# A change to a kernel

A Trainium2 kernel in raw Bass. Each change is traced through the code before it is run; then its result is given, and at the end why.

## The inputs

From the reference program:

~~~python
D_MODEL = 1024
BATCH = 1
SEQ = 2048
DEPTH = 2
DEC_BATCH = 8
DEC_SEQ = 8
PAST_LEN = 8192
PAGE_SIZE = 128
N_EVEN = (DEPTH + 1) // 2
N_ODD = DEPTH // 2
HEAD_DIM = 64
H_FOX = 8
H_RET = 8
FOX_W = H_FOX * HEAD_DIM
RET_W = H_RET * HEAD_DIM
MIX_W = FOX_W + RET_W
EVEN_IN = 3 * FOX_W + H_FOX + 3 * RET_W + MIX_W
EVEN_SPLITS = [FOX_W, 2 * FOX_W, 3 * FOX_W, 3 * FOX_W + H_FOX, 3 * FOX_W + H_FOX + RET_W, 3 * FOX_W + H_FOX + 2 * RET_W, 3 * FOX_W + H_FOX + 3 * RET_W]
Q_BLOCK = 128
RET_CHUNK = 128
ROPE_BASE = 10000.0
LRU_W = D_MODEL
LRU_BLOCKS = 8
LRU_BW = LRU_W // LRU_BLOCKS
CONV_W = 4
LRU_C = 8.0
PLE_DIM = 256
NORM_EPS = 1e-6
NEG_INF = -1e30
kernel_name = 'fox_retention_rglru_hybrid_step'
F32 = jnp.float32
~~~

The reference program's inputs, by name, type and shape:

~~~text
x_prompt: float32 [1, 2048, 1024]
x_sample: float32 [8, 8, 1024]
cache_fox_k: float32 [1, 640, 128, 8, 64]
cache_fox_v: float32 [1, 640, 128, 8, 64]
cache_fox_logf: float32 [1, 640, 128, 8]
page_table: int32 [8, 64]
state_ret: float32 [1, 8, 8, 64, 64]
state_lru_h: float32 [1, 8, 1024]
state_lru_conv: float32 [1, 8, 3, 1024]
p_prompt: float32 [2, 1, 2048, 256]
p_sample: float32 [2, 8, 8, 256]
norm_w: float32 [2, 1024]
w_in_even: float32 [1, 1024, 4104]
b_forget: float32 [1, 8]
ret_gn_w: float32 [1, 512]
w_out_even: float32 [1, 1024, 1024]
w_in_odd: float32 [1, 1024, 2048]
conv_w: float32 [1, 4, 1024]
conv_b: float32 [1, 1024]
gate_r_w: float32 [1, 8, 128, 128]
gate_r_b: float32 [1, 1024]
gate_i_w: float32 [1, 8, 128, 128]
gate_i_b: float32 [1, 1024]
lru_lambda: float32 [1, 1024]
w_out_odd: float32 [1, 1024, 1024]
ple_proj: float32 [2, 256, 1024]
ple_norm_w: float32 [2, 1024]
ple_gate_w: float32 [2, 1024, 1024]
final_norm_w: float32 [1024]
~~~

## The kernel

This version passes the check below. Parts that the changes do not touch are left out, as marked.

~~~python
from contextlib import ExitStack
import numpy as np
import concourse.bass as bass
from concourse import mybir
F32 = mybir.dt.float32
F32R = mybir.dt.float32r
I32 = mybir.dt.int32
ACT = mybir.ActivationFunctionType
ALU = mybir.AluOpType
AX = mybir.AxisListType
P = 128
D = 1024
KC = D // P
SEQ = 2048
NB, NS = 8, 8
ROWS = NB * NS
# ... lines 17 to 24 left out
PAGE = 128
# ... lines 26 to 29 left out
    def __init__(self, sem, per=1, ahead=None):
        self.sem, self.per, self.ahead = sem, per, LEAD * per if ahead is None else ahead
    def at(self, t, j=None):
        j = self.per - 1 if j is None else j
        value = t * self.per + j + (self.ahead + 1)
        assert (value if isinstance(value, int) else value.min_val) > 0, (self.sem, t, j)
        return self.sem, value
def lead(eng, *counts):
    for c in counts:
        eng.sem_inc(c.sem, c.ahead)
class Phase:
# ... lines 41 to 46 left out
    def sb(self, name, shape, dt=F32):
        return self.ctx.enter_context(self.nc.sbuf_tensor(f"{self.name}_{name}", shape, dt))
    def ps(self, name, shape, dt=F32):
        return self.ctx.enter_context(self.nc.psum_tensor(f"{self.name}_{name}", shape, dt))
    def sem(self, name):
        self.sems.append(self.nc.alloc_semaphore(f"{self.name}_{name}"))
# ... lines 53 to 55 left out
def each_tile(eng, step, tiles=T, unroll=2, peel=3):
# ... lines 57 to 59 left out
        for par in range(2):
# ... lines 61 to 72 left out
    def __init__(self, ph, pieces, bufs, more=()):
# ... lines 74 to 94 left out
def in_proj(nc, io, half):
    with ExitStack() as ctx:
        ph = Phase(nc, ctx, f"in{half}")
# ... lines 98 to 154 left out
        def _(sp):
            for s in u_stored + z_stored:
                sp.sem_inc(s, 16)
# ... lines 158 to 201 left out
        def _(act):
            lead(act, sumsq, rms, hi_cut, *[evac[g] for g in by_act])
            def norm(t, i, par):
# ... lines 205 to 214 left out
            def step(t, i, par):
                if first and not static(t + 1, LAST):
                    norm(t + 1, i + par, 1 - par)
# ... lines 218 to 223 left out
            if first:
                norm(0, 0, 0)
# ... lines 226 to 231 left out
        def _(dve):
            lead(dve, mean, rstd, xn_made, lo_cut, products, *[evac[g] for g in range(GN) if g not in by_act])
            def norm(t, i, par):
# ... lines 235 to 262 left out
            def step(t, i, par):
                if first and not static(t + 1, LAST):
                    norm(t + 1, i + par, 1 - par)
# ... lines 266 to 279 left out
            if first:
                dve.wait_ge(consts_in, 48)
                norm(0, 0, 0)
# ... lines 283 to 288 left out
        def _(pe):
            lead(pe, turned, z_done)
            def turn(t):
# ... lines 292 to 310 left out
            def step(t, i, par):
# ... lines 312 to 317 left out
                if first and not static(t + 1, LAST):
                    turn(t + 1)
                group(t, par, 2)
                group(t, par, 3)
            if first:
                pe.wait_ge(consts_in, 48)
                turn(0)
            each_tile(pe, step)
def forget_gates(nc, io):
    with ExitStack() as ctx:
        ph = Phase(nc, ctx, "forget")
# ... lines 329 to 334 left out
        before = ph.sb("before", [P, P])
# ... lines 336 to 339 left out
        ps_n = ph.ps("ps_n", [P, P])
# ... lines 341 to 359 left out
        def _(dve):
# ... lines 361 to 367 left out
            dve.tensor_tensor_scan(before[:, :], consts[:, 3, :], total[:, :], 0.0, ALU.mult, ALU.add).then_inc(step_done, 1)
            dve.wait_ge(step_done, 4)
            dve.tensor_tensor(total[:, :], total[:, :], before[:, :], ALU.subtract).then_inc(step_done, 1)
# ... lines 371 to 373 left out
            dve.tensor_copy(cut[:, 0, :], ps_n[:, :]).then_inc(step_done, 1)
            dve.wait_ge(step_done, 7)
            dve.tensor_tensor(cut[:, 1, :], ps_n[:, :], cut[:, 0, :].bitcast(F32), ALU.subtract).then_inc(step_done, 1)
# ... lines 377 to 384 left out
        def _(pe):
# ... lines 386 to 391 left out
            pe.transpose(ps_n[:, :], neg[:, :], consts[:, 0, :]).then_inc(pe_done, 1)
def past_gates_and_sample_retention(nc, io):
    with ExitStack() as ctx:
        ph = Phase(nc, ctx, "prep")
        NP = io["n_pages"]
# ... lines 397 to 399 left out
        keep = ph.sb("keep", [P, H, PAGE])
# ... lines 401 to 454 left out
        def _(sp):
# ... lines 456 to 458 left out
            sp.dma_start(keep[:, :, :], io["head_keep"]).then_inc(tables_in, 16)
# ... lines 460 to 550 left out
        def _(dve):
            def sums_behind(r):
# ... lines 553 to 556 left out
                dve.tensor_tensor_scan(incl[:, x].rearrange("p h k -> p (h k)"), keep[:, :, :].rearrange("p h k -> p (h k)"),
# ... lines 558 to 570 left out
            dve.wait_ge(scored, 1)
            dve.tensor_tensor(sc[:, :, :], ps_s[0:ROWS, :].rearrange("p (h r) -> p h r", h=H), dec[:, :, :], ALU.mult).then_inc(masked, 1)
            def spread_v(h):
                if h >= 2:
                    dve.wait_ge(updated, h - 1)
                dve.tensor_tensor(v_spread[:, h % 2], nat[:, 2, h * HD:(h + 1) * HD].unsqueeze(1).broadcast_to([ROWS, NB, HD]),
                                  spread[:, :, :], ALU.mult).then_inc(spread_made, 1)
            spread_v(0)
            sums_behind(2)
            sums_behind(3)
            for h in range(H):
                if h + 1 < H:
                    spread_v(h + 1)
                if h >= 2:
                    dve.wait_ge(new_stored[h % 2], 16 * (h // 2))
                dve.wait_ge(updated, h + 1)
                dve.scalar_tensor_tensor(out=new[:, h % 2], in0=state[:, :, h, :], scalar=float(io["gamma_new"][h]),
                                         in1=ps_u[0:HD, h % 2, :].rearrange("p (b e) -> p b e", b=NB), op0=ALU.mult,
                                         op1=ALU.add).then_inc(added, 1)
def attention(nc, io):
    with ExitStack() as ctx:
        ph = Phase(nc, ctx, "att")
        GQ = SEQ // G
        B4 = G // P
        steps = sum(B4 * (g + 1) for g in range(GQ))
        MROW = 96
        NP = io["n_pages"]
        PAIRS = H // 2
        R = 2 * NS
        KG = G // PAGE
        NKG = NP // KG
        NVC = NKG // 2
# ... lines 603 to 645 stand in the diff
                out.append((0.0, "s_place"))
            if v:
                out.append((0.0, "s_exp_new"))
            for n in range(NKG):
                c, y = n // 2, n % 2
# ... lines 651 to 681 stand in the diff
                out += [(0.2, "s_weigh_new"), (0.1, "s_move")]
            if k:
                out += [(1.0, "s_score", NKG - 1), (0.3, "s_keep", NVC - 1)]
            if v:
                out += [(0.3, "s_moved"), (0.6, "s_pick")]
            if k:
                out += [(0.6, "s_top", NVC - 1), (0.4, "s_negate")]
            if v:
                out += [(0.4, "s_share"), (0.6, "s_rows")]
            if k:
# ... lines 692 to 715 stand in the diff
        nat = ph.sb("fox_natural", [P, 2, PT, HD])
        q_a = ph.sb("fox_q_a", [P, 2, SEQ], F32R)
        q_b = ph.sb("fox_q_b", [P, 2, SEQ], F32R)
        k_a = ph.sb("fox_k_a", [P, 2, SEQ], F32R)
# ... lines 720 to 726 stand in the diff
        inv = ph.sb("fox_inv", [P, B4])
        out_sb = ph.sb("fox_out", [P, PT, HD])
        pages = ph.sb("samp_pages", [1, NB * NP], I32)
        turned_qk = ph.sb("samp_turned_qk", [P, 2, PAIRS, ROWS])
        q_bd = ph.sb("samp_q_diagonal", [P, 2, 2, PAIRS, 2 * R])
        k_cur = ph.sb("samp_k_current", [P, 2, PAIRS, NS])
        sel = ph.sb("samp_sel", [4 * H, P])
        sel_new = ph.sb("samp_sel_new", [H, P])
        sel_r = ph.sb("samp_sel_r", [4 * H, P], F32R)
        causal = ph.sb("samp_causal", [P, NS])
        own = ph.sb("samp_own_half", [P, 2, 2, HD])
        swap = ph.sb("samp_swap", [P, P])
        keep = ph.sb("samp_keep", [H, ROWS])
        lf_t = ph.sb("samp_lf_t", [H, ROWS])
        cum_new = ph.sb("samp_cum_new", [H, ROWS])
        bias_new = ph.sb("samp_bias_new", [P, NB, NS])
        k_ring = ph.sb("samp_k_ring", [P, 2, KG, W])
        v_ring = ph.sb("samp_v_ring", [P, KG, 2, W])
        v_new = ph.sb("samp_v_new", [NS, 2, W])
        rel = ph.sb("samp_rel", [4 * H, 2, G], F32R)
        kt = ph.sb("samp_kt", [P, 2, PAIRS, G])
        sc = ph.sb("samp_scores", [P, WIDE])
        sc_new = ph.sb("samp_scores_new", [P, 2, NS])
        tops = ph.sb("samp_tops", [P, 2, NVC + 1])
        top_s = ph.sb("samp_top", [P, 2])
        stats = ph.sb("samp_stats", [P, 2, 2])
        prob_s = ph.sb("samp_prob", [P, 2, G])
        prob_new = ph.sb("samp_prob_new", [P, NS])
        sums = ph.sb("samp_sums", [P, NVC + 1])
        prob_t = ph.sb("samp_prob_t", [P, 2, KG * P + R])
        prob_new_t = ph.sb("samp_prob_new_t", [NS, P])
        moved = ph.sb("samp_moved", [P, 2, 2])
# ... lines 759 to 761 left out
        whole = ph.sb("samp_whole", [P, 2])
# ... lines 763 to 768 left out
        ps_n = ph.ps("fox_ps_n", [P, G])
# ... lines 770 to 783 left out
        looked = ph.count("looked", steps)
        look_masked = ph.count("look_masked", PT)
        maxed = ph.count("maxed", steps)
        topped = ph.count("topped", GQ)
        top_high = ph.count("top_high", GQ)
        top_low = ph.count("top_low", GQ)
        top_turned = ph.count("top_turned", GQ)
        scored = ph.count("scored", steps)
        score_masked = ph.count("score_masked", PT)
        exped = ph.count("exped", steps, 4)
        weighed = ph.count("weighed", steps, 4)
        o_copied = ph.count("o_copied", GQ)
        o_turned = ph.count("o_turned", GQ)
        inverted = ph.count("inverted", GQ)
        normed = ph.count("normed", GQ)
        turned = ph.count("turned", 2 * GQ)
        high_kept = ph.count("high_kept", 2 * GQ)
        low_kept = ph.count("low_kept", 2 * GQ)
        doubled = ph.count("doubled", 2 * GQ)
        x_read = ph.sem("odd_bank_read")
# ... lines 804 to 822 left out
        s_kept = ph.count("s_kept", NVC)
        s_maxed = ph.count("s_maxed", NVC)
# ... lines 825 to 829 left out
        s_exped = ph.count("s_exped", NVC)
        flipped = ph.count("s_flipped", NVC)
        flip_kept = ph.count("s_flip_kept", NVC)
        s_weighed = ph.count("s_weighed", 2 * NVC, 4)
# ... lines 834 to 842 left out
        def x_free(t, u):
            return x_read, t * XU + (XU + u)
        def run(handlers):
            def one(t, i, par, listed):
                for kind, *rest in listed:
                    if kind in handlers:
                        handlers[kind](t, i, par, *rest)
            def step(t, i, par):
                one(t, i, par, events[static(t, H - 2)])
            return one, step
# ... lines 853 to 864 left out
        def _(sp):
            sp.sem_inc(stored, 16)
            for n, (dst, name) in enumerate([(ident, "identity"), (mask, "causal_bias"), (mask_t, "causal_bias_t")]):
                sp.dma_start(dst[:, :], io[name]).then_inc(consts_in, 16)
            for dst, src in [(pages[:, :], io["page_row"]),
                             (nat_s[:, 0, :], io["fq"][LAST, 0:ROWS, :]), (nat_s[:, 1, :], io["fk"][LAST, 0:ROWS, :]),
                             (sel[:, :], io["slab_rows"]), (sel_new[:, :], io["slab_heads"]), (causal[:, :], io["causal_slab"]),
                             (own[:, :, :, :], io["own_half"]), (keep[:, :], io["batch_keep"]), (swap[:, :], io["slab_swap"])]:
                sp.dma_start(dst, src).then_inc(s_consts_in, 16)
            def load_page(b, j, p):
                page = sp.value_load(pages[0:1, bass.ds(b * NP + j * KG + p, 1)], min_val=0, max_val=io["n_pool"] - 1)
                sp.dma_start(k_ring[:, j % 2, p, :], row(io["cache_k"], page)).then_inc(kp_in[j % 2][p], 16)
# ... lines 877 to 896 left out
            def s_turn(t, i, par, n, p):
# ... lines 898 to 902 left out
            def s_score(t, i, par, n):
                b = t + 1
                if n % 2 == 0 or (static(b, NB - 2) and n // 2 + 2 >= NVC):
                    return
                sp.wait_ge(*s_scored.at(b, n))
                if n // 2 + 2 < NVC:
                    load_bias(b, n // 2 + 2)
                else:
                    load_bias(b + 1, n // 2 + 2 - NVC)
            one, step = run({"s_turn": s_turn, "s_score": s_score})
            one(-1, -1, 1, opening)
# ... lines 914 to 932 left out
        def _(pool):
            lead(pool, doubled)
            set_rows(pool, 1, pool_set)
            def load_pages(b, c, y):
                for p in range(2 * y, 2 * y + 2):
                    for g in range(2):
                        page = pool.value_load(pages[0:1, bass.ds(b * NP + c * VC + g * KG + p, 1)], min_val=0, max_val=io["n_pool"] - 1)
                        pool.dma_start(v_ring[:, p, g, :], row(io["cache_v"], page)).then_inc(vp_in[y], 16)
# ... lines 941 to 943 left out
            def turn(t, i, par, dt, j, u):
# ... lines 945 to 948 left out
                pool.sem_inc(pool_passed, 1)
# ... lines 950 to 954 left out
            def s_weigh(t, i, par, c, y):
                if last_head(t) and c + 1 >= NVC:
                    return
                pool.wait_ge(*s_weighed.at(t, 2 * c + y))
                if c + 1 < NVC:
# ... lines 960 to 967 left out
            one, step = run({"turn": turn, "s_weigh": s_weigh, "s_exp_new": s_exp_new})
            one(-1, -1, 1, opening)
            each_tile(pool, step, H, peel=2)
        @block.scalar
        def _(act):
            lead(act, exped, o_copied, high_kept, placed, k_even, s_kept, s_exped, new_exped, shared)
            act.sem_inc(x_read, OPEN)
# ... lines 975 to 982 left out
            def top_keep(t, i, par, dt, g, u):
                t, i, par = ahead(t, i, par, dt)
                act.wait_ge(*top_turned.at(t, g))
                act.copy(q_b[MROW:MROW + 2, par, g * G:(g + 1) * G], ps_x[0:2, :]).then_inc(x_read, 1)
            def exps(t, i, par, g, s, kt):
                r = max(kt - B4 * g, 0) * P
                act.wait_ge(*(score_masked.at(t, kt) if kt >= B4 * g else scored.at(t, s)))
                act.wait_ge(*(weighed.at(t, s - 4) if s >= 4 else weighed.at(t - 1, s - 4 + steps)))
                act.activation(prob[:, s % 4, r:G], ps_k[:, s % 2, r:G], ACT.Exp).then_inc(exped.sem, 1)
            def copy_out(t, i, par, g):
                act.wait_ge(*weighed.at(t, sum(B4 * (x + 1) for x in range(g + 1)) - 1))
                act.wait_ge(*(o_turned.at(t, g - 1) if g else o_turned.at(t - 1)))
                act.copy(o_t[:, :], ps_o[0:HD + 1, :]).then_inc(o_copied.sem, 1)
            def turn(t, i, par, dt, j, u):
# ... lines 997 to 1000 left out
            def s_place(t, i, par):
# ... lines 1002 to 1005 left out
                    for g in range(2):
                        at = g * R + half * NS
                        act.copy(q_bd[rows, bpar, g, :, at:at + NS], turned_qk[rows, 0, :, bass.ds(b * NS, NS)])
                act.copy(k_cur[:, bpar, :, :], turned_qk[:, 1, :, bass.ds(b * NS, NS)]).then_inc(placed.sem, 1)
            def s_turn(t, i, par, n, p):
                if p % 2:
                    return
                b = t + 1
                act.wait_ge(*s_turned.at(b, n * KG + p))
                if p == 0:
                    act.wait_ge(*s_scored.at(b, n - 2))
                act.copy(kt[:, n % 2, :, p * PAGE:(p + 1) * PAGE], ps_t[:, :].rearrange("p (a k) -> p a k", a=PAIRS)).then_inc(k_even.sem, 1)
            def s_keep(t, i, par, c):
                b = t + 1
                act.wait_ge(*s_scored.at(b, 2 * c + 1))
                act.wait_ge(*s_exped.at(b - 1, c))
                act.copy(sc[:, c * G:(c + 1) * G], ps_s[:, :]).then_inc(s_kept.sem, 1)
            def s_exp(t, i, par, dt, c):
                t, i, par = ahead(t, i, par, dt)
                if c == 0:
                    act.wait_ge(*negated.at(t))
                    act.wait_ge(*s_kept.at(t))
                    act.wait_ge(*totalled.at(t - 1))
                act.wait_ge(*flipped.at(t, c - 2))
                act.activation(prob_s[:, c % 2, :], sc[:, c * G:(c + 1) * G], ACT.Exp,
                               bias=stats[:, par, 0:1], accum_out=sums[:, c:c + 1]).then_inc(s_exped.sem, 1)
            def s_exp_new(t, i, par):
                act.wait_ge(*new_biased.at(t))
                act.wait_ge(*new_flipped.at(t - 1))
                act.activation(prob_new[:, :], sc_new[:, par, :], ACT.Exp, bias=stats[:, par, 0:1],
                               accum_out=sums[:, NVC:NVC + 1]).then_inc(new_exped.sem, 1)
            def s_share(t, i, par):
# ... lines 1038 to 1048 stand in the diff
            lead(dve, look_masked, maxed, topped, top_high, top_low, score_masked, inverted, normed, low_kept,
                 k_odd, s_maxed, new_biased, new_maxed, s_topped, negated, flip_kept, new_kept, totalled, closing, out_kept)
            dve.memset(v[:, :, :, HD:HD + 1], 1.0).then_inc(ones_set, 1)
            set_rows(dve, 0, rows_set)
            dve.memset(q_bd[:, :, :, :, :], 0.0)
            dve.memset(prob_t[:, :, KG * P:], 0.0).then_inc(bd_zeroed, 1)
            dve.wait_ge(s_consts_in, 9 * 16)
            dve.wait_ge(set_pe, 3)
            dve.tensor_copy(lf_t[:, :], ps_v[0:H, 0, 0:ROWS]).then_inc(setup, 1)
            dve.wait_ge(setup, 1)
            dve.tensor_tensor_scan(cum_new[:, :], keep[:, :], lf_t[:, :], 0.0, ALU.mult, ALU.add).then_inc(setup, 1)
            dve.wait_ge(set_pe, 4)
            dve.tensor_tensor(bias_new[:, :, :], causal[:, :].unsqueeze(1).broadcast_to([P, NB, NS]),
                              ps_v[:, 0, 0:ROWS].rearrange("p (b s) -> p b s", b=NB), ALU.subtract).then_inc(setup, 1)
            dve.wait_ge(consts_in, 48)
            def look(t, i, par, dt, g, b, c, n):
                t, i, par = ahead(t, i, par, dt)
                w = G if c < g else (b % B4 + 1) * P
                dve.wait_ge(*looked.at(t, n))
# ... lines 1068 to 1078 stand in the diff
                dve.wait_ge(*top_high.at(t, g))
                dve.scalar_tensor_tensor(out=neg_top[:, :, 1], in0=top[:, :], scalar=-1.0, in1=neg_top[:, :, 0].bitcast(F32),
                                         op0=ALU.mult, op1=ALU.subtract).then_inc(top_low.sem, 1)
            def mask_score(t, i, par, g, s, kt):
                if kt >= B4 * g:
                    r = (kt - B4 * g) * P
                    dve.wait_ge(*scored.at(t, s))
                    dve.tensor_tensor(ps_k[:, s % 2, r:r + P], ps_k[:, s % 2, r:r + P], mask_t[:, :], ALU.add).then_inc(score_masked.sem, 1)
            def norm(t, i, par, g, u):
                x = ps_x[:, :].rearrange("p (b n) -> p b n", b=B4)
                dve.wait_ge(*o_turned.at(t, g))
                dve.reciprocal(inv[:, :], x[:, :, HD]).then_inc(inverted.sem, 1)
                dve.wait_ge(*inverted.at(t, g))
                if g == 0:
                    dve.wait_ge(stored, 16 * (t + 1))
                dve.tensor_tensor(out_sb[:, g * B4:(g + 1) * B4, :], x[:, :, 0:HD],
                                  inv[:, :].unsqueeze(2).broadcast_to([P, B4, HD]), ALU.mult).then_inc(normed.sem, 1)
                dve.wait_ge(*normed.at(t, g))
                dve.sem_inc(x_read, 1)
            def turn(t, i, par, dt, j, u):
                t, i, par = ahead(t, i, par, dt)
                c = slice((j // 2) * G, (j // 2 + 1) * G)
                dve.wait_ge(*high_kept.at(t, j))
                dst = q_a[HD:P, par, c] if j % 2 == 0 else k_b[0:HD, par, c]
                high = (q_a if j % 2 == 0 else k_a)[0:HD, par, c].bitcast(F32)
                dve.tensor_tensor(dst, ps_x[0:HD, :], high, ALU.subtract).then_inc(low_kept.sem, 1)
                dve.wait_ge(*low_kept.at(t, j))
                dve.sem_inc(x_read, 1)
            def s_turn(t, i, par, n, p):
                if p % 2 == 0:
                    return
                b = t + 1
# ... lines 1111 to 1113 left out
                dve.tensor_copy(kt[:, n % 2, :, p * PAGE:(p + 1) * PAGE], ps_t[:, :].rearrange("p (a k) -> p a k", a=PAIRS)).then_inc(k_odd.sem, 1)
            def s_top(t, i, par, c):
                dve.wait_ge(*s_kept.at(t + 1, c))
                dve.tensor_reduce(tops[:, 1 - par, c:c + 1], sc[:, c * G:(c + 1) * G], AX.X, ALU.max).then_inc(s_maxed.sem, 1)
            def s_flip(t, i, par, c):
# ... lines 1119 to 1121 left out
            def s_bias_new(t, i, par):
# ... lines 1123 to 1129 left out
                dve.tensor_reduce(tops[:, bpar, NVC:NVC + 1], sc_new[:, bpar, :], AX.X, ALU.max).then_inc(new_maxed.sem, 1)
            def s_negate(t, i, par):
# ... lines 1132 to 1134 left out
                dve.tensor_reduce(top_s[:, bpar:bpar + 1], tops[:, bpar, :], AX.X, ALU.max).then_inc(s_topped.sem, 1)
# ... lines 1136 to 1141 left out
                dve.wait_ge(*new_weighed.at(t - 1))
                dve.tensor_copy(prob_new_t[:, :], flip_at).then_inc(new_kept.sem, 1)
            def s_total(t, i, par):
                dve.wait_ge(*new_exped.at(t))
                dve.wait_ge(*s_exped.at(t))
                dve.wait_ge(*stat_moved.at(t - 2))
                dve.tensor_reduce(stats[:, par, 1:2], sums[:, :], AX.X, ALU.add).then_inc(totalled.sem, 1)
            def s_moved(t, i, par):
                dve.wait_ge(*stat_moved.at(t))
                dve.wait_ge(*closing.at(t - 1, 8))
                dve.tensor_copy(moved[:, 0, :], stats[:, par, :])
                dve.tensor_copy(moved[:, 1, :], stat_at).then_inc(closing.sem, 1)
                dve.wait_ge(*closing.at(t, 0))
                dve.tensor_reduce(least[:, :], moved[:, :, 0], AX.X, ALU.min).then_inc(closing.sem, 1)
            def s_pick(t, i, par):
                dve.wait_ge(*new_weighed.at(t))
                dve.tensor_tensor(masked[:, :, :, :].rearrange("p g n d -> p (g n d)"), ps_v[:, 0:2, :].rearrange("p g e -> p (g e)"),
                                  own[:, :, :, :].rearrange("p g n d -> p (g n d)"), ALU.mult).then_inc(closing.sem, 1)
                dve.wait_ge(*closing.at(t, 2))
                dve.tensor_tensor(picked[:, :, :], masked[:, :, 0, :], masked[:, :, 1, :], ALU.add).then_inc(closing.sem, 1)
            def s_rows(t, i, par):
                dve.wait_ge(*shared.at(t))
                dve.tensor_tensor(parts[:, :], share[:, :], moved[:, :, 1], ALU.mult).then_inc(closing.sem, 1)
                dve.wait_ge(*closing.at(t, 4))
                dve.tensor_reduce(whole[:, 0:1], parts[:, :], AX.X, ALU.add).then_inc(closing.sem, 1)
                dve.wait_ge(*closing.at(t, 5))
                dve.reciprocal(whole[:, 1:2], whole[:, 0:1]).then_inc(closing.sem, 1)
                dve.wait_ge(*closing.at(t, 6))
                dve.tensor_scalar(factor[:, :], share[:, :], whole[:, 1:2], None, ALU.mult).then_inc(closing.sem, 1)
                dve.wait_ge(*closing.at(t, 7))
                dve.tensor_scalar(scaled[:, :], picked[:, 0, :], factor[:, 0:1], None, ALU.mult).then_inc(closing.sem, 1)
                dve.wait_ge(*closing.at(t, 8))
# ... lines 1174 to 1180 stand in the diff
            each_tile(dve, step, H, peel=2)
        @block.tensor
        def _(pe):
            lead(pe, looked, top_turned, scored, weighed, o_turned, turned,
                 s_turned, s_scored, new_scored, flipped, s_weighed, new_flipped, new_weighed, stat_moved)
            pe.wait_ge(consts_in, 48)
            pe.wait_ge(s_consts_in, 9 * 16)
            for n in range(2):
                for a in range(PAIRS):
                    at = (n * PAIRS + a) * ROWS
                    last = pe.transpose(ps_t[:, at:at + ROWS], nat_s[:, n, a * P:(a + 1) * P], ident[0:ROWS, 0:ROWS])
                last.then_inc(set_pe, 1)
            pe.transpose(ps_v[0:H, 0, 0:ROWS], io["logf"][0:ROWS, LAST, :], ident[0:ROWS, 0:ROWS]).then_inc(set_pe, 1)
            pe.wait_ge(setup, 2)
            pe.matmul(ps_v[:, 0, 0:ROWS], sel_new[:, :], cum_new[:, :], start=True, stop=True).then_inc(set_pe, 1)
            pe.wait_ge(sel_cut, 1)
            pe.wait_ge(qk_kept, 2)
            pe.wait_ge(bd_zeroed, 1)
            pe.wait_ge(setup, 3)
            pe.wait_ge(rows_set, 2)
            pe.wait_ge(pool_set, 2)
            pe.wait_ge(ones_set, 1)
            def look(t, i, par, dt, g, b, c, n):
                t, i, par = ahead(t, i, par, dt)
                if n == 0:
                    pe.wait_ge(*doubled.at(t))
                    pe.wait_ge(*low_kept.at(t))
                    pe.wait_ge(cum_in[par], 16 * (i + 1))
                pe.wait_ge(*(maxed.at(t, n - 1) if n else maxed.at(t - 1)))
                w = G if c < g else (b % B4 + 1) * P
                q, k = slice(b * P, (b + 1) * P), slice(c * G, c * G + w)
                pe.matmul(ps_n[:, 0:w], q_a[:, par, q], k_a[:, par, k], start=True, stop=False)
                pe.matmul(ps_n[:, 0:w], q_b[0:MROW, par, q], k_b[0:MROW, par, k], start=False, stop=True).then_inc(looked.sem, 1)
            def turn_top(t, i, par, dt, g, u):
                pe.wait_ge(*x_free(t, u))
                t, i, par = ahead(t, i, par, dt)
                pe.wait_ge(*top_low.at(t, g))
                for b in range(B4):
                    last = pe.transpose(ps_x[0:2, b * P:(b + 1) * P], neg_top[:, b, :].bitcast(F32), ident[:, :])
                last.then_inc(top_turned.sem, 1)
            def score(t, i, par, g, s, kt):
                r = max(kt - B4 * g, 0) * P
                if kt == 0:
                    pe.wait_ge(*top_in_place(t, g))
                pe.wait_ge(*(exped.at(t, s - 2) if s >= 2 else exped.at(t - 1, s - 2 + steps)))
                k, q = slice(kt * P, (kt + 1) * P), slice(g * G + r, (g + 1) * G)
# ... lines 1227 to 1234 stand in the diff
                r = max(kt - B4 * g, 0) * P
                pe.wait_ge(*exped.at(t, s))
                if kt == 0:
                    pe.wait_ge(v_in[par], 16 * (i + 1))
                    pe.wait_ge(*(o_copied.at(t, g - 1) if g else o_copied.at(t - 1)))
                pe.matmul(ps_o[0:HD + 1, r:G], v[:, par, kt, :], prob[:, s % 4, r:G],
                          start=kt == 0, stop=kt == B4 * (g + 1) - 1).then_inc(weighed.sem, 1)
            def turn_out(t, i, par, g, u):
                pe.wait_ge(*x_free(t, u))
                pe.wait_ge(*o_copied.at(t, g))
                for b in range(B4):
                    last = pe.transpose(ps_x[:, b * P:b * P + HD + 1], o_t[:, b * P:(b + 1) * P], ident[0:HD + 1, 0:HD + 1])
                last.then_inc(o_turned.sem, 1)
            def turn(t, i, par, dt, j, u):
                if not (isinstance(t, int) and t < 0 and j == 0):
                    pe.wait_ge(*x_free(t, u))
                t, i, par = ahead(t, i, par, dt)
                pe.wait_ge(head_in, 32 * (t + 1))
                pe.sem_inc(pe_passed, 1)
                for b in range(B4):
                    last = pe.transpose(ps_x[0:HD, b * P:(b + 1) * P], nat[:, j % 2, (j // 2) * B4 + b, :], ident[:, :])
                last.then_inc(turned.sem, 1)
            def page_bank_read(t, kind, n):
                listed = [(e[0], e[1:]) for e in (opening if isinstance(t, int) and t < 0 else events[last_head(t)]) if e[0] in ("s_turn", "s_flip")]
                at = listed.index((kind, n))
                if at:
                    before, arg = listed[at - 1]
                elif isinstance(t, int) and t < 0:
                    return None
                else:
                    t, before, arg = t - 1, "s_turn", (NKG - 1, KG - 1)
                if before == "s_flip":
# ... lines 1267 to 1269 left out
            def s_turn(t, i, par, n, p):
                b = t + 1
                pe.wait_ge(kp_in[n % 2][p], 16 * (b * (NKG // 2) + n // 2 + 1))
                free = page_bank_read(t, "s_turn", (n, p))
# ... lines 1274 to 1278 left out
            def s_score(t, i, par, n):
                b, bpar, c, y = t + 1, 1 - par, n // 2, n % 2
                if y == 0:
                    pe.wait_ge(rel_in[c % 2], 32 * (b * (NVC // 2) + c // 2 + 1))
# ... lines 1283 to 1286 left out
                for a in range(PAIRS):
                    last = pe.matmul(ps_s[2 * R * a:2 * R * (a + 1), :], q_bd[:, bpar, y, a, :], kt[:, y, a, :],
                                     start=False, stop=y == 1, skip_group_check=True)
                last.then_inc(s_scored.sem, 1)
            def s_flip(t, i, par, c):
                pe.wait_ge(*s_exped.at(t, c))
                pe.wait_ge(*page_bank_read(t, "s_flip", (c,)))
                pe.sem_inc(pe_passed, 1)
# ... lines 1295 to 1297 left out
            def s_weigh(t, i, par, c, y):
# ... lines 1299 to 1306 left out
                pe.wait_ge(vp_in[y], 16 * KG * (t * NVC + c + 1))
                for p in range(2 * y, 2 * y + 2):
                    for g in range(2):
                        for a in range(PAIRS):
                            strip, at = slice(2 * R * a, 2 * R * (a + 1)), p * P + 2 * R * a + R * g
                            last = pe.matmul(ps_v[strip, g, :], prob_t[:, c % 2, at:at + 2 * R], v_ring[:, p, g, a * P:(a + 1) * P],
                                             start=c == 0 and p == 0, stop=c == NVC - 1 and p == KG - 1 and g == 1, skip_group_check=True)
# ... lines 1314 to 1322 left out
            def s_flip_new(t, i, par):
# ... lines 1324 to 1326 left out
                pe.sem_inc(pe_passed, 1)
                pe.transpose(flip_at, prob_new[:, :], ident[:, :]).then_inc(new_flipped.sem, 1)
            def s_weigh_new(t, i, par):
                pe.wait_ge(*new_kept.at(t))
                pe.wait_ge(v_new_in[par], 16 * (i + 1))
                pe.sem_inc(pe_passed, 1)
# ... lines 1333 to 1340 left out
            one, step = run({"look": look, "top": turn_top, "score": score, "weigh": weigh, "out": turn_out, "turn": turn, "s_turn": s_turn,
                             "s_score": s_score, "s_flip": s_flip, "s_weigh": s_weigh, "s_score_new": s_score_new, "s_flip_new": s_flip_new,
                             "s_weigh_new": s_weigh_new, "s_move": s_move})
            one(-1, -1, 1, opening)
            each_tile(pe, step, H, peel=2)
def retention(nc, io):
    with ExitStack() as ctx:
        ph = Phase(nc, ctx, "ret")
        PAIRS = H // 2
# ... lines 1350 to 1424 left out
        def _(sp):
            sp.sem_inc(a_stored, 32)
# ... lines 1427 to 1516 left out
        def _(dve):
# ... lines 1518 to 1547 left out
            def centre(t, i, par):
# ... lines 1549 to 1554 left out
                dve.tensor_reduce(mean[:, 0, :], src, AX.X, ALU.add).then_inc(sum_made.sem, 1)
# ... lines 1556 to 1563 left out
            def step(t, i, par):
                dve.wait_ge(*squared.at(t))
                dve.tensor_reduce(var[:, 0, :], sq[:, :, :], AX.X, ALU.add).then_inc(var_sum.sem, 1)
# ... lines 1567 to 1596 left out
        def _(pe):
# ... lines 1598 to 1607 left out
            def score(t):
# ... lines 1609 to 1647 left out
            def step(t, i, par):
# ... lines 1649 to 1655 left out
                if prompt(t + 2):
                    score(t + 2)
                turn_gated(t)
            turn_qk(0, 0, 0)
            score(0)
# ... lines 1661 to 1664 left out
            score(1)
            each_tile(pe, step)
def tail(nc, io, layer):
    with ExitStack() as ctx:
        ph = Phase(nc, ctx, f"tail{layer}")
# ... lines 1670 to 1678 left out
        for src, hi, lo, kc in [(io["ple_proj"][layer], wp_hi, wp_lo, PK),
                                ((io["w_out_even"] if first else io["w_out_odd"])[0], wo_hi, wo_lo, KC),
                                (io["ple_gate_w"][layer], wg_hi, wg_lo, KC)]:
            for g in range(2):
                for k in range(kc):
                    cols = slice(g * G, (g + 1) * G)
                    pieces.append((src[k * P:(k + 1) * P, cols], hi[:, k, cols], lo[:, k, cols]))
# ... lines 1686 to 1745 left out
        def _(sp):
            sp.sem_inc(out_stored, 32 if first else 16)
            for s in h_stored:
                sp.sem_inc(s, 16)
# ... lines 1750 to 1904 left out
        def _(pe):
# ... lines 1906 to 1931 left out
            def turn(src, done, free):
# ... lines 1933 to 1951 left out
            def turn_h1(t, par):
                turn(h[:, par, :], h1_turned, [[h1_made.at(t), h1_low.at(t - 1, g)] + ([u_low.at(t - 1, g)] if first else [])
                                               for g in range(2)])
            def step(t, i, par):
# ... lines 1956 to 1958 left out
                if first:
                    turn(e, u_turned, [[u_made.at(t), h1_low.at(t, g), u_low.at(t - 1, g)] for g in range(2)])
# ... lines 1961 to 1974 left out
def lru(nc, io, half):
    with ExitStack() as ctx:
        ph = Phase(nc, ctx, f"lru{half}")
# ... lines 1978 to 2068 left out
        def before(c, t, b, k):
# ... lines 2070 to 2082 left out
        def _(sp):
            for s in y_stored:
                sp.sem_inc(s, 32)
# ... lines 2086 to 2125 left out
        def _(act):
# ... lines 2127 to 2137 left out
            def keep(t, i, par, b):
                act.wait_ge(*x_done.at(t, b))
                act.wait_ge(*(conv.at(t, 3 * b - 4) if b >= 2 else conv.at(t - 1, 3 * b - 4 + 3 * BH)))
                act.wait_ge(*before(carried, t, b, 2))
# ... lines 2142 to 2144 left out
                act.wait_ge(*before(x_gated, t, b, 2))
                act.activation(rows(xc[:, b % 2, :], t), window(t, b, 0), ACT.Identity, scale=chan[:, b, 0:1], bias=chan[:, b, 4:5])\
                    .then_inc(conv0.sem, 1)
            def gate(t, i, par, b):
                n = n_of(t)
                act.wait_ge(*before(silu_made, t, b, 1))
                act.wait_ge(*g_done.at(t, b))
                act.activation(tg[:, 0:n], ps_g[:, b % 2, 0:n], ACT.Tanh, scale=0.5).then_inc(g_tanh.sem, 1)
                act.wait_ge(*before(x_gated, t, b, 1))
# ... lines 2154 to 2157 left out
                act.wait_ge(*before(scanned, t, b, 1))
                act.activation(led(aa, t), rows(tr, t), ACT.Exp, scale=chan[:, b, 8:9], bias=chan[:, b, 8:9]).then_inc(a_made.sem, 1)
                act.wait_ge(*before(q_made, t, b, 1))
                act.activation(th[:, 0:n], tr[:, 0:n], ACT.Tanh, scale=chan[:, b, 8:9], bias=chan[:, b, 8:9]).then_inc(la_tanh.sem, 1)
                act.wait_ge(*q_made.at(t, b))
                act.wait_ge(*before(b_made, t, b, 1))
# ... lines 2164 to 2169 left out
            def step(t, i, par):
                for b in range(BH):
                    if b + 1 < BH:
                        keep(t, i, par, b + 1)
                    elif not static(t + 1, LG):
                        keep(t + 1, i + par, 1 - par, 0)
# ... lines 2176 to 2180 left out
            keep(0, 0, 0, 0)
            each_group(act, step)
        @block.vector
        def _(dve):
# ... lines 2185 to 2197 left out
            def convolve(t, i, par, b):
                first = xb[:, b % 2, 0:NB * (NS + CW - 1)].rearrange("p (n s) -> p n s", n=NB)[:, :, 0:CW - 1] if sample(t) \
                    else xb[:, b % 2, 0:CW - 1]
                dve.wait_ge(*before(conv0, t, b, 2))
                dve.wait_ge(*before(carried, t, b, 2))
# ... lines 2203 to 2217 left out
            def recur(t, i, par, b):
# ... lines 2219 to 2223 left out
                dve.wait_ge(*before(b_made, t, b, 1))
# ... lines 2225 to 2230 left out
                dve.wait_ge(*before(rooted, t, b, 1))
# ... lines 2232 to 2235 left out
                dve.wait_ge(*before(scanned, t, b, 1))
# ... lines 2237 to 2244 left out
                dve.wait_ge(*before(y_made, t, b, 1))
# ... lines 2246 to 2254 left out
                dve.wait_ge(*before(y_low, t, b, 1))
# ... lines 2256 to 2269 left out
        def _(pe):
            lead(pe, x_done, g_done, gates_done)
            def project_rows(t, i, par):
                pe.wait_ge(u_in[par], 32 * (i + 1))
                for n, (bank, free) in enumerate([(ps_x, x_kept), (ps_g, silu_made)]):
                    pe.wait_ge(weights.low, (n + 1) * KC)
                    pe.wait_ge(*before(free, t, 0, 2))
# ... lines 2277 to 2280 left out
            def turn_rows(t, b):
                for n, (bank, done, free) in enumerate([(ps_x, x_done, x_kept), (ps_g, g_done, silu_made)]):
                    pe.wait_ge(rows_kept, n + 1)
                    pe.wait_ge(*before(free, t, b, 2))
                    pe.transpose(bank[:, b % 2, 0:ROWS], new_rows[:, n, b * P:(b + 1) * P], ident[0:ROWS, 0:ROWS]).then_inc(done.sem, 1)
            def project(t, i, par, b):
# ... lines 2287 to 2292 left out
                for n, (bank, done, free) in enumerate([(ps_x, x_done, x_kept), (ps_g, g_done, silu_made)]):
                    pe.wait_ge(weights.low, (n + 1) * KC)
                    pe.wait_ge(*before(free, t, b, 2))
# ... lines 2296 to 2303 left out
            def gate(t, i, par, b):
                n = n_of(t)
                pe.wait_ge(*conv.at(t, 3 * b + 2))
                pe.wait_ge(*before(i_tanh, t, b, 2))
# ... lines 2308 to 2333 left out
def tables(n_pages):
# ... lines 2335 to 2362 left out
    def decay(at):
        diff = at[None, None, :] - at[:, None, None]
        return np.where(diff >= 0, np.exp(np.maximum(diff, 0) * log_gamma[None, :, None]), 0)
    c["decay"] = decay(i)
    of_row = log_gamma.reshape(H // 2, 2).T.repeat(HD, axis=0)
    c["q_decay"] = np.exp((i[None, None, :] + 1) * of_row[:, :, None])
    c["k_decay"] = np.exp((P - 1 - i)[:, None] * log_gamma[None]).repeat(HD, axis=1)
    c["state_decay"] = np.exp(P * of_row).repeat(P, axis=1)
    c["decay_new"] = decay(s) * (batch[:, None, None] == batch[None, None, :])
    c["q_decay_new"] = np.broadcast_to(np.exp((s[None, None, :] + 1) * log_gamma[None, :, None]), (HD, H, ROWS))
    c["k_decay_new"] = np.exp((NS - 1 - s)[:, None] * log_gamma[None]).repeat(HD, axis=1)
    c["own_batch"] = np.broadcast_to((batch[:, None] == np.arange(NB))[:, :, None], (ROWS, NB, HD))
    return {k: v.astype(f32) for k, v in c.items()}, np.exp(NS * log_gamma)
# ... lines 2376 to 2426 left out
~~~

## The check

Each version is built for the chip and then run in the instruction-level simulator with its race detector on. The run must end, and the outputs must be finite and agree with the reference within bounds. A version can fail by a data race, a semaphore race, a deadlock, NaN or inf, wrong values, a read of memory that it has not written, or a refusal by the build. The simulator fills memory that was never written with NaN and refuses most reads of bytes that still belong to an earlier tile.

## Change 1, to the kernel above

~~~diff
--- before.py
+++ after.py
@@ -603,43 +603,54 @@
         VC = 2 * KG
         WIDE = NVC * G
         assert NP * PAGE == 2 * WIDE and NB == H
+        def group_of(s):
+            g = next(g for g in range(GQ) if s < B4 * (g + 1) * (g + 2) // 2)
+            return g, s - B4 * g * (g + 1) // 2
+        def looks(n):
+            g, j = group_of(n)
+            return g, g * B4 + j // (g + 1), j % (g + 1)
         def fox_events(last):
-            out, u, n, s = [], 0, 0, 0
-            for g in range(GQ):
-                ng, dt = (g + 1, 0) if g + 1 < GQ else (0, 1)
-                chunks = [] if dt and last else [(b, c) for b in range(ng * B4, ng * B4 + B4) for c in range(ng + 1)]
-                first_n = 0 if dt else sum(B4 * (x + 1) for x in range(ng))
-                st = B4 * (g + 1)
-                wait_for = max(st - 2, 1)
-                sent = 0
-                for k in range(st + 2):
-                    if k < st:
-                        out.append((0.46 * cut_width(k - B4 * g), "score", g, s + k, k))
-                        want = min(len(chunks), -(-len(chunks) * (k + 1) // wait_for))
-                        while sent < want:
-                            b, c = chunks[sent]
-                            out.append((0.46, "look", dt, ng, b, c, first_n + sent))
-                            sent += 1
-                    if g and k == 1:
-                        out.append((0.2, "out", g - 1, u))
+            out, u = [], 0
+            for s in range(steps + 2):
+                if s < steps:
+                    g, kt = group_of(s)
+                    pair = [("score", g, s, kt)]
+                    cost = 0.46 * cut_width(kt - B4 * g)
+                    dt, n = (s + AHEAD) // steps, (s + AHEAD) % steps
+                    if not (dt and last):
+                        ng, b, c = looks(n)
+                        pair.append(("look", dt, ng, b, c, n))
+                        cost += 0.46
+                    out.append((cost, *pair))
+                if s >= 2:
+                    g, kt = group_of(s - 2)
+                    out.append((0.87 * cut_width(kt - B4 * g), ("weigh", g, s - 2, kt)))
+                    if kt == B4 * (g + 1) - 1:
+                        out.append((0.0, ("keep", g)))
+                if s < steps:
+                    out.append((0.0, ("exp", *group_of(s)[:1], s, group_of(s)[1])))
+                    if not (dt and last) and n == B4 * (ng + 1) * (ng + 2) // 2 - 1:
+                        out.append((0.0, ("make_top", dt, ng)))
+                    before = (s + AHEAD - 1) // steps, (s + AHEAD - 1) % steps
+                    pg = looks(before[1])[0]
+                    if s and not (before[0] and last) and before[1] == B4 * (pg + 1) * (pg + 2) // 2 - 1:
+                        out.append((0.45, ("top", before[0], pg, u)))
                         u += 1
-                    if k >= 2:
-                        out.append((0.87 * cut_width(k - 2 - B4 * g), "weigh", g, s + k - 2, k - 2))
-                    if k == st - 2 and chunks:
-                        out.append((0.45, "top", dt, ng, u))
+                    if group_of(s)[1] == 3 and group_of(s)[0]:
+                        out.append((0.25, ("out", group_of(s)[0] - 1, u)))
                         u += 1
-                    if g == GQ - 2 and 2 <= k < 10 and not last:
-                        out.append((0.45, "turn", 1, k - 2, u))
+                    if not last and TURN <= s < TURN + 2 * GQ:
+                        out.append((0.45, ("turn", 1, s - TURN, u)))
                         u += 1
-                out.append((0.0, "keep", g))
-                s += st
-            return out + [(0.2, "out", GQ - 1, u)]
+            return out + [(0.25, ("out", GQ - 1, u))]
         def cut_width(over):
             return 1.0 - 0.25 * max(over, 0)
         def fox_opening():
-            out = [(0.45, "turn", 1, j, OPEN + j) for j in range(2 * GQ)]
-            out += [(0.46, "look", 1, 0, b, 0, b) for b in range(B4)]
-            return out + [(0.45, "top", 1, 0, XU - 2)]
+            out = [(0.45, ("turn", 1, j, OPEN + j)) for j in range(2 * GQ)]
+            out += [(0.46, ("look", 1, *looks(n), n)) for n in range(AHEAD)]
+            for g in range(2):
+                out += [(0.0, ("make_top", 1, g)), (0.45, ("top", 1, g, XU - 2 + g))]
+            return out
         def samp_events(k, v):
             out = []
             if k:
@@ -651,31 +662,29 @@
                 if v and y == 0 and c + 1 < NVC:
                     out.append((0.0, "s_exp", 0, c + 1))
                 if k:
-                    out.append((0.45, "s_turn", n, 0))
+                    out += [(0.45, "s_turn", n, 0), (0.45, "s_turn", n, 1)]
                 if v and n == 0:
                     out.append((0.45, "s_flip", 0))
                 if k:
-                    out.append((0.45, "s_turn", n, 1))
+                    out.append((0.45, "s_turn", n, 2))
                     if n:
                         out.append((1.0, "s_score", n - 1))
                 if v:
                     out.append((1.0, "s_weigh", c, y))
                 if k and n == 0:
                     out.append((0.3, "s_score_new"))
-                if k and n and n % 2 == 0:
-                    out.append((0.0, "s_keep", c - 1))
-                if k and n == 0:
-                    out.append((0.0, "s_bias_new"))
                 if k:
-                    out.append((0.45, "s_turn", n, 2))
-                if k and n and n % 2 == 0:
+                    out.append((0.45, "s_turn", n, 3))
+                    if n and y == 0:
+                        out.append((0.0, "s_keep", c - 1))
+                    if n == 0:
+                        out.append((0.0, "s_bias_new"))
+                if v and y == 1 and c + 1 < NVC:
+                    out.append((0.45, "s_flip", c + 1))
+                if k and n and y == 1 and c:
                     out.append((0.0, "s_top", c - 1))
                 if v and n == 1:
                     out.append((0.2, "s_flip_new"))
-                if k:
-                    out.append((0.45, "s_turn", n, 3))
-                if v and y == 1 and c + 1 < NVC:
-                    out.append((0.45, "s_flip", c + 1))
                 if v and n == NKG - 2:
                     out.append((0.0, "s_total"))
             if v:
@@ -692,24 +701,33 @@
                 out.append((0.3, "s_exp", 1, 0))
             return out
         def merge(fox, samp):
-            out, since = [], 9.0
-            whole = sum(e[0] for e in fox) * 0.97, max(sum(e[0] for e in samp), 1e-6)
+            out, since = [], {"page": 9.0, "look": 9.0}
+            whole = sum(e[0] for e in fox), max(sum(e[0] for e in samp), 1e-6)
             done, at = [0.0, 0.0], [0, 0]
+            def kinds(e):
+                return {"page" if k in ("s_turn", "s_flip") else k for k in (x[0] for x in e[1:])}
+            def early(e):
+                return any(since[k] < SPACE for k in since if k in kinds(e))
             while at[0] < len(fox) or at[1] < len(samp):
                 pick = 1 if at[0] == len(fox) or (at[1] < len(samp) and done[1] / whole[1] <= done[0] / whole[0]) else 0
-                if pick == 1 and at[0] < len(fox) and samp[at[1]][1] in ("s_turn", "s_flip") and since < SPACE:
-                    pick = 0
+                if at[0] < len(fox) and at[1] < len(samp) and early((fox, samp)[pick][at[pick]]) and not early((fox, samp)[1 - pick][at[1 - pick]]):
+                    pick = 1 - pick
                 e = (fox, samp)[pick][at[pick]]
                 at[pick] += 1
                 done[pick] += e[0]
-                since = 0.0 if e[1] in ("s_turn", "s_flip") else since + e[0]
-                out.append(e[1:])
+                for k in since:
+                    since[k] = 0.0 if k in kinds(e) else since[k] + e[0]
+                out += e[1:]
             return out
         SPACE = 0.85
+        AHEAD = 18
+        TURN = 8
         XU = 16
         OPEN = XU - 2 - 2 * GQ
-        opening = merge(fox_opening(), samp_events(True, False))
-        events = [merge(fox_events(last), samp_events(not last, True)) for last in (False, True)]
+        def single(listed):
+            return [(cost, tuple(e)) for cost, *e in listed]
+        opening = merge(fox_opening(), single(samp_events(True, False)))
+        events = [merge(fox_events(last), single(samp_events(not last, True))) for last in (False, True)]
         ident = ph.sb("ident", [P, P])
         mask = ph.sb("mask", [P, P])
         mask_t = ph.sb("mask_t", [P, P])
@@ -720,7 +738,7 @@
         k_b = ph.sb("fox_k_b", [P, 2, SEQ], F32R)
         v = ph.sb("fox_v_one", [P, 2, PT, HD + 1])
         prob = ph.sb("fox_prob", [P, 4, G])
-        part_max = ph.sb("fox_part_max", [P, 2, B4, GQ])
+        part_max = ph.sb("fox_part_max", [P, GQ, B4, GQ])
         top = ph.sb("fox_top", [P, B4])
         neg_top = ph.sb("fox_neg_top", [P, B4, 2], F32R)
         o_t = ph.sb("fox_o_t", [HD + 1, G])
@@ -1038,11 +1056,9 @@
                 act.wait_ge(*closing.at(t, 1))
                 act.wait_ge(*closing.at(t - 1, 7))
                 act.activation(share[:, :], moved[:, :, 0], ACT.Exp, bias=least[:, :], scale=-1.0).then_inc(shared.sem, 1)
-            one, step = run({"top": top_keep, "score": exps, "keep": copy_out, "turn": turn, "s_place": s_place, "s_turn": s_turn,
+            one, step = run({"top": top_keep, "exp": exps, "keep": copy_out, "turn": turn, "s_place": s_place, "s_turn": s_turn,
                              "s_keep": s_keep, "s_exp": s_exp, "s_exp_new": s_exp_new, "s_share": s_share})
             one(-1, -1, 1, opening)
-            act.wait_ge(x_read, XU - 1)
-            act.sem_inc(x_read, 1)
             each_tile(act, step, H, peel=2)
         @block.vector
         def _(dve):
@@ -1068,11 +1084,14 @@
                 if c == g:
                     dve.tensor_tensor(ps_n[:, w - P:w], ps_n[:, w - P:w], mask[:, :], ALU.add).then_inc(look_masked.sem, 1)
                     dve.wait_ge(*look_masked.at(t, b))
-                dve.tensor_reduce(part_max[:, g % 2, b % B4, c:c + 1], ps_n[:, 0:w], AX.X, ALU.max).then_inc(maxed.sem, 1)
-            def make_top(t, i, par, dt, g, u):
+                if n == B4 * g * (g + 1) // 2:
+                    dve.wait_ge(*topped.at(t - 1, g))
+                dve.tensor_reduce(part_max[:, g, b % B4, c:c + 1], ps_n[:, 0:w], AX.X, ALU.max).then_inc(maxed.sem, 1)
+            def make_top(t, i, par, dt, g):
                 t, i, par = ahead(t, i, par, dt)
                 dve.wait_ge(*maxed.at(t, sum(B4 * (x + 1) for x in range(g + 1)) - 1))
-                dve.tensor_reduce(top[:, :], part_max[:, g % 2, :, 0:g + 1], AX.X, ALU.max).then_inc(topped.sem, 1)
+                dve.wait_ge(*(top_low.at(t, g - 1) if g else top_low.at(t - 1)))
+                dve.tensor_reduce(top[:, :], part_max[:, g, :, 0:g + 1], AX.X, ALU.max).then_inc(topped.sem, 1)
                 dve.wait_ge(*topped.at(t, g))
                 dve.wait_ge(*(top_turned.at(t, g - 1) if g else top_turned.at(t - 1)))
                 dve.tensor_scalar(neg_top[:, :, 0], top[:, :], -1.0, None, ALU.mult).then_inc(top_high.sem, 1)
@@ -1174,7 +1193,7 @@
                 dst = out_s[:, t, :] if isinstance(t, int) else out_s[:, bass.ds(t, 1), :].rearrange("p o d -> p (o d)")
                 dve.scalar_tensor_tensor(out=dst, in0=picked[:, 1, :], scalar=factor[:, 1:2], in1=scaled[:, :], op0=ALU.mult, op1=ALU.add)\
                     .then_inc(out_kept.sem, 1)
-            one, step = run({"look": look, "top": make_top, "score": mask_score, "out": norm, "turn": turn, "s_turn": s_turn, "s_top": s_top,
+            one, step = run({"look": look, "make_top": make_top, "score": mask_score, "out": norm, "turn": turn, "s_turn": s_turn, "s_top": s_top,
                              "s_flip": s_flip, "s_bias_new": s_bias_new, "s_negate": s_negate, "s_flip_new": s_flip_new, "s_total": s_total,
                              "s_moved": s_moved, "s_pick": s_pick, "s_rows": s_rows})
             one(-1, -1, 1, opening)
@@ -1227,8 +1246,8 @@
                 pe.matmul(ps_k[:, s % 2, r:G], k_a[:, par, k], q_a[:, par, q], start=True, stop=False)
                 pe.matmul(ps_k[:, s % 2, r:G], k_b[0:MROW + 2, par, k], q_b[0:MROW + 2, par, q], start=False, stop=True).then_inc(scored.sem, 1)
             def top_in_place(t, g):
-                if g == 0:
-                    return x_read, t * XU + (XU - 1)
+                if g < 2:
+                    return x_read, t * XU + (XU - 1 + g)
                 u = [e[3] for e in events[last_head(t)] if e[0] == "top" and e[1] == 0 and e[2] == g][0]
                 return x_read, t * XU + XU + u + 1
             def weigh(t, i, par, g, s, kt):
~~~

### Trace

1. Hunks in order.
 - 603: `group_of`, `looks`; `fox_events` and `fox_opening` rebuilt as (cost, event, ...) with looks running 18 ahead of scores. Events "exp" and "make_top" are new.
 - 651: order of `s_turn`, `s_flip`, `s_keep`, `s_bias_new`, `s_top`, `s_flip_new`.
 - 692: `merge` takes several events per entry; `AHEAD`, `TURN`, `single`.
 - 720: `part_max` second dim 2 to GQ.
 - 1038: ACT table key "exp"; the filler wait and increment on `x_read` removed.
 - 1068: a wait on `topped`, `make_top` signature, a wait on `top_low`.
 - 1174: DVE table key. 1227: `top_in_place` for g < 2.

2. Numbers. `ps_n` is [P, G] with GQ = SEQ // G; `s % 4` and `sum(B4*(g+1))` agree with G = 512: GQ = 4, B4 = 4, steps = 40. `group_of` boundaries 4*(g+1)*(g+2)//2 are 4, 12, 24, 40. looks(0) = (0,0,0); looks(11) = (1,7,1); looks(17) has j = 5, so (2,9,2); looks(39) = (3,15,3). These are the indices of the old chunk lists, b outer and c inner. The diagonal look has c = g once per b, so `look_masked.at(t, b)` still climbs 0..15.

3. Look sequence over tiles. The opening does n = 0..17. Tile t at s does n = (s+18) % 40: s = 0 gives 18, s = 21 gives 39, s = 22 gives dt = 1, n = 0, and s = 39 gives n = 17. The next tile begins at 18, so none is skipped or doubled. In the last tile, s = 22..39 add no look; `n` and `ng` are still bound, and `not (dt and last)` stops their use. PE waits `maxed.at(t, n - 1)`, which the previous look always supplies, also across n = 0.

4. Do the handlers get the right arguments? "look" gives dt, g, b, c, n; "exp" gives g, s, kt, as `exps(t, i, par, g, s, kt)` asks; "make_top" gives dt, g; "top" gives dt, g, u on PE and ACT. ACT no longer answers "score", DVE no longer "top". `merge` does `out += e[1:]`, a tuple of event tuples, and `single` wraps the sample events likewise. `run` unpacks each with `kind, *rest`, and `listed.index((kind, n))` still compares tuples. Names AHEAD and TURN are bound before `opening = ...`.

5. Does `x_read` still add up? ACT starts it at OPEN = 16-2-8 = 6. Opening turns have u = 6..13; turn j = 0 waits for nothing, turn j waits for x_free(-1, u) = u, and each unit adds one, reaching 14. Top 0 has u = 14 and brings 15; top 1 has u = 15 and brings 16. The old filler supplied the sixteenth, so its removal balances.

6. A middle tile. Group ends n = 23 (s = 5), 39 (s = 21), 43 (s = 25), 51 (s = 33) put "top" at s = 6, 22, 26, 34. Outs come at s = 7, 15, 27 and the end; turns at s = 8..15. Units: top g2 u=0, out0 1, turns 0..6 at 2..8, out1 9, turn7 10, top g3 11, next g0 12, out2 13, next g1 14, out3 15. That is 16 = XU. Tile 0's u = 0 waits for 16, which step 5 supplies. The last tile has only 2 tops and 4 outs, but nothing follows it.

7. `top_in_place` for g < 2 waits t*16+15+g, yet in a middle tile the next head's tops are u = 12 and 14. Is the count too low? Unit u of tile t-1 leaves t*16+u+1. g = 0 waits for 15, the end of unit 14, later than unit 12's 13. g = 1 waits for 16, the end of out3, later than unit 14. Both are merely late; out3 stands before tile t's s = 4, so there is no cycle. At t = 0 the values 15 and 16 are met by exactly the two opening tops. For g = 2 the top is at s = 6 before score s = 12, and for g = 3 at s = 22 before s = 24. The increments from ACT and DVE are chained, since PE waits for unit u before it fills `ps_x` for unit u + 1.

8. `part_max[:, g, ...]` survives while group g + 1 runs. Overwrite: the first look of g waits `topped.at(t - 1, g)`; in the opening that is at most 4*LEAD for per 4, which `lead` supplies. Read: `make_top` waits the group's last `maxed`, and columns 0..g are all written. `top` is rewritten only after `top_low.at(t, g - 1)`, the last reader; `neg_top` only after `top_turned` of g - 1. In the opening, make_top 1 waits for top 0, which is listed before it. Growth is 128 bytes per partition.

9. Do the prompt waits form a cycle? score(s) needs exp(s-2), listed at s-2. exp(s) needs weigh(s-4), listed at s-2, and the mask, listed with score s. weigh(s-2) needs exp(s-2). "keep" g stands before exp(s) on ACT and needs weigh(s-2), just listed before it; its `o_turned(g-1)` was out g-1, at kt = 3 of group g, earlier. weigh with kt = 0 needs `o_copied(g-1)`: keep g-1 is at the first kt + 1, that weigh one step later. All point backwards. `ps_k` slot s % 2 and `prob` slot s % 4 keep their guards.

10. Turns at s = 8..15 fill the other parity of q_a, q_b, k_a, k_b. Its readers were tile t-1's scores and looks, earlier on PE; matmuls complete in program order, as the Trainium skill's TensorE page states, and ACT and DVE write after `turned`. Look n = 0 at s = 22 waits `doubled`, `low_kept`, `cum_in`. The loads behind `head_in` and `cum_in` are in lines left out.

11. Sample events. Page bank: turn 0, turn 1, flip 0, turn 2, score, weigh, turn 3, then flip c+1. `page_bank_read` takes the predecessor from the list itself. The list's last entry in a k tile remains s_turn (NKG-1, KG-1), since no flip follows at n = NKG-1, which is what the branch for `at == 0` assumes. s_flip 0 still precedes s_weigh 0,0.

12. `s_keep` c-1 at n = 2c comes after s_score 2c-1 and before s_score 2c at n = 2c+1. `s_top` c-1 moves to n = 2c+1, behind its `s_kept`; c runs to NVC-1, so chunks 0..NVC-2 are done and the tail does NVC-1. `s_bias_new` stays between s_weigh 0,0 and 0,1, and `s_flip_new` between s_weigh 0,1 and 1,0. So any guard of a bank shared with the weighing meets the same order; the banks of `flip_at` and the new scores are in lines left out.

13. Weighing. No printed line yields a lost count, an unguarded rewrite or a backward wait. The riskiest new access is the rewrite of `part_max[:, g]` and `top` with looks 18 ahead, closed by `dve.wait_ge(*topped.at(t - 1, g))` and the `top_low` wait; next is the `q_b` row read, closed by the conservative values of step 7. What stays open is the left-out loaders and bank views. The forecast is that the version passes.

Verdict before the run: it passes the check (chance of passing: 86 in 100).

### Result

The version passed the check. It also gave the right result on a Trainium2 chip.

## Why change 1 passed

A near version failed with a data race:

~~~text
RaceCondition: Single-core race (core 0)
WRITE(att_fox_top) without proper synchronization with prior op READ(att_fox_top) which is DVE instruction #455, but this WRITE is only synchronized with DVE instructions through #454.
Prior Instruction I-14661 : DVE TensorScalarPtr wait:S[att_top_high]>=9 out=[dt.float32r@att_fox_neg_top_set+1:[[8, 128], [2, 4]]] in=[dt.float32@att_fox_top_set:[[4, 128], [1, 4]], -1, dt.float32@att_fox_neg_top_set:[[8, 128], [2, 4]]] op0=AluOpType.mult reverse0=False op1=AluOpType.subtract reverse1=False apply_transpose=False is_tensor_scalar_addr=False is_scalar_tensor_tensor=True is_tensor_tensor_scan=False negate_second_output=False  update:S[att_top_low]++1
[cut]
~~~

From that version to this one:

~~~diff
--- before.py
+++ after.py
@@ -1091,4 +1091,5 @@
                 t, i, par = ahead(t, i, par, dt)
                 dve.wait_ge(*maxed.at(t, sum(B4 * (x + 1) for x in range(g + 1)) - 1))
+                dve.wait_ge(*(top_low.at(t, g - 1) if g else top_low.at(t - 1)))
                 dve.tensor_reduce(top[:, :], part_max[:, g, :, 0:g + 1], AX.X, ALU.max).then_inc(topped.sem, 1)
                 dve.wait_ge(*topped.at(t, g))
~~~

The easiest place to break is the single `top` tile. Each `make_top` reduces into it, and the last reader is the `scalar_tensor_tensor` that increments `top_low`. The new `fox_opening` lists `make_top` 0, `top` 0, `make_top` 1 in a row. Without a wait, group 1's reduce waits only for its maxima, all made before that read; the `top_turned` wait comes after the write. `dve.wait_ge(*(top_low.at(t, g - 1) if g else top_low.at(t - 1)))` orders the write behind that read.

The near version lacks exactly this line. Its message names a write of `att_fox_top` against a read of it by the instruction that waits `att_top_high` >= 9 and updates `att_top_low`. With four counts a head, 9 = 4(t + LEAD) + j + 1 forces j = 0, so group 0 was being read. `LEAD` is not printed; likely this is head 0 in the opening.

The old kernel had no such wait either. Its opening made only one top. Before the next, DVE waited on `scored` or `o_turned`, which PE raises only after work that had waited for `top_low`.

The rule is from the message: here, between two DVE instructions, order on the same engine does not count; a wait or an explicit drain must cover the earlier read. The overwrite of `part_max[:, g]` is closed likewise by `topped.at(t - 1, g)`.

The trace in hindsight. The forecast was right. Step 8 decided it: it names the rewrite of `top` after `top_low.at(t, g - 1)`, the line whose absence failed in the near version. The unit list of step 6 recounts to 16, the opening of step 5 ends at 16, and `part_max` grows by 128 bytes a partition. Step 10 rested on loaders left out, and step 12 on bank views left out; the pass settles those doubts for this version. Step 8 closed the hazard without showing why earlier waits no longer cover it in the opening.

To carry over. When a reschedule puts two producers of one single-buffered tile back to back, check that the second write waits for the count of the last read, even on the same engine, because the waits that lay between them may be gone.
